# A change to a kernel

A Trainium2 kernel in Tile for eight cores. Each change is traced through the code before it is run; then its result is given, and at the end why.

## The inputs

From the reference program:

~~~python
D_MODEL = 1024
BATCH = 1
SEQ = 256
DEPTH = 2
HEAD_DIM = 64
MLA_HEADS = 6
MLA_NOPE = 64
MLA_ROPE = 32
MLA_V = 64
MLA_Q_RANK = 256
MLA_KV_RANK = 128
ROPE_THETA = 10000.0
MLA_Q_BLOCK = 128
MOBA_HEADS = 6
MOBA_BLOCK = 256
MOBA_TOPK = 3
MOBA_Q_CHUNK = 32
DIL_PATTERNS = ((128, 1), (512, 4), (2048, 16))
DIL_GROUP_HEADS = 4
DIL_HEADS = DIL_GROUP_HEADS * len(DIL_PATTERNS)
N_ALIBI = DIL_HEADS + MOBA_HEADS
N_BRANCHES = 3
D_FF = 2816
NORM_EPS = 1e-6
NEG_INF = -1e30
MLA_IN = MLA_Q_RANK + MLA_KV_RANK + MLA_ROPE
MOBA_IN = 3 * MOBA_HEADS * HEAD_DIM
DIL_IN = 3 * DIL_HEADS * HEAD_DIM
GATE_IN = N_BRANCHES * D_MODEL
IN_COLS = MLA_IN + MOBA_IN + DIL_IN + GATE_IN
MLA_OUT = MLA_HEADS * MLA_V
MOBA_OUT = MOBA_HEADS * HEAD_DIM
DIL_OUT = DIL_GROUP_HEADS * HEAD_DIM
kernel_name = 'hybrid_mla_moba_dilated_block'
_drawn_inputs = setup_float32
def setup_float32(seed: int = 0) -> dict:
    key = jax.random.key(0)
    ks = jax.random.split(key, 20)
    def nrm(k, shape, fan_in):
        return jax.random.normal(k, shape, jnp.float32) * (fan_in ** -0.5)
    def gain(k, shape):
        return 1.0 + 0.01 * jax.random.normal(k, shape, jnp.float32)
    return {
        'x': jax.random.normal(ks[0], (BATCH, SEQ, D_MODEL), jnp.float32),
        'ffn1_norm': gain(ks[1], (DEPTH, D_MODEL)),
        'ffn1_w_gate': nrm(ks[2], (DEPTH, D_MODEL, D_FF), D_MODEL),
        'ffn1_w_up': nrm(ks[3], (DEPTH, D_MODEL, D_FF), D_MODEL),
        'ffn1_w_down': nrm(ks[4], (DEPTH, D_FF, D_MODEL), D_FF),
        'mix_norm': gain(ks[5], (DEPTH, D_MODEL)),
        'w_in': nrm(ks[6], (DEPTH, D_MODEL, IN_COLS), D_MODEL),
        'q_norm': gain(ks[7], (DEPTH, MLA_Q_RANK)),
        'w_uq': nrm(ks[8], (DEPTH, MLA_Q_RANK, MLA_HEADS * (MLA_NOPE + MLA_ROPE)), MLA_Q_RANK),
        'kv_norm': gain(ks[9], (DEPTH, MLA_KV_RANK)),
        'w_ukv': nrm(ks[10], (DEPTH, MLA_KV_RANK, MLA_HEADS * (MLA_NOPE + MLA_V)), MLA_KV_RANK),
        'w_br_mla': nrm(ks[11], (DEPTH, MLA_OUT, D_MODEL), MLA_OUT),
        'w_br_moba': nrm(ks[12], (DEPTH, MOBA_OUT, D_MODEL), MOBA_OUT),
        'w_br_dil': nrm(ks[13], (DEPTH, DIL_OUT, D_MODEL), DIL_OUT),
        'w_out': nrm(ks[14], (DEPTH, D_MODEL, D_MODEL), D_MODEL),
        'ffn2_norm': gain(ks[15], (DEPTH, D_MODEL)),
        'ffn2_w_gate': nrm(ks[16], (DEPTH, D_MODEL, D_FF), D_MODEL),
        'ffn2_w_up': nrm(ks[17], (DEPTH, D_MODEL, D_FF), D_MODEL),
        'ffn2_w_down': nrm(ks[18], (DEPTH, D_FF, D_MODEL), D_FF),
        'final_norm': gain(ks[19], (D_MODEL,)),
    }
def setup_float32(seed=0):
    import zlib
    import numpy as np
    out = dict(_drawn_inputs(seed))
    spreads = {}
    factors = {'ffn1_norm': 8.0,
     'mix_norm': 8.0,
     'q_norm': 8.0,
     'kv_norm': 8.0,
     'ffn2_norm': 8.0,
     'final_norm': 5.682}
    for name, (base, spread) in spreads.items():
        noise = np.random.default_rng([zlib.crc32(name.encode()), seed]).standard_normal(out[name].shape)
        drawn = base * np.exp(spread * noise) if base else spread * noise
        out[name] = jnp.asarray(drawn.astype(out[name].dtype))
    for name, factor in factors.items():
        out[name] = (out[name] * factor).astype(out[name].dtype)
    return out
def setup_inputs():
    return {k: jnp.asarray(v).astype(jnp.bfloat16) for k, v in setup_float32(0).items()}
~~~

## The kernel

This version passes the check below. Parts that the changes do not touch are left out, as marked.

~~~python
import numpy as np
import ml_dtypes
import concourse.bass as bass
from concourse import mybir
F32 = mybir.dt.float32
F16 = mybir.dt.float16
BF = mybir.dt.bfloat16
I32 = mybir.dt.int32
A = mybir.AluOpType
AF = mybir.ActivationFunctionType
AX = mybir.AxisListType.X
NCORE = 8
GROUPS = [list(range(8))]
T = 128
STREAMS = (0, 1)
ALL8 = ("core_a", "core_b", "hbm")
EPS = 1e-6
ENGINES = {mybir.EngineType.PE, mybir.EngineType.Activation, mybir.EngineType.DVE, mybir.EngineType.Pool}
NEG = -1e30
def input_shard_spec():
    col = (None, None, ALL8)
    return {
        "ffn1_w_gate": col, "ffn1_w_up": col, "ffn1_w_down": col,
        "ffn2_w_gate": col, "ffn2_w_up": col, "ffn2_w_down": col,
        "w_br_mla": col, "w_br_moba": col, "w_br_dil": col, "w_out": col,
    }
class Cols:
    def __init__(self):
        self.n = 0
        self.at = {}
    def add(self, name, width):
        self.at[name] = (self.n, self.n + width)
        self.n += width
def _tables():
    bf = ml_dtypes.bfloat16
    slopes = (2.0 ** (-8.0 * np.arange(1, 19, dtype=np.float32) / 18)).astype(np.float32)
    pos = np.arange(256)
    dist = (pos[:, None] - pos[None, :]).astype(np.float32)
    cb = Cols()
    for n, w in (("iq", 384), ("ik2", 192), ("ik3", 64), ("ikr", 96), ("ikrr", 96), ("iv1", 192), ("iv4", 192), ("oq", 1), ("ok", 1),
                 ("bh0", 384), ("bl0", 384), ("bh1", 768), ("bl1", 768)):
        cb.add(n, w)
    cf = Cols()
    for n, w in (("fm", 1), ("epsz", 2), ("qs", 1), ("pen", 9), ("flag", 9), ("one", 8), ("rope", 1024)):
        cf.add(n, w)
    tb = np.zeros((8, 128, cb.n), np.float32)
    tf = np.zeros((8, 128, cf.n), np.float32)
    offs = np.zeros((8, 16), np.int32)
    inv = 10000.0 ** (-np.arange(0, 32, 2, dtype=np.float32) / 32)
    ang = pos[:, None].astype(np.float32) * inv[None, :]
    cos, sin = np.cos(ang).T.astype(np.float32), np.sin(ang).T.astype(np.float32)
    cos, sin = np.concatenate([cos, cos]), np.concatenate([sin, sin])
    for r in range(8):
        B = lambda n: tb[r][:, cb.at[n][0]:cb.at[n][1]]
        Fl = lambda n: tf[r][:, cf.at[n][0]:cf.at[n][1]]
        mla = r in (4, 5)
        for u in range(3):
            ok = dist >= 0
            if mla:
                b = np.where(ok, 0.0, NEG)
            else:
                if r < 4:
                    s = slopes[u * 4 + r]
                    ok = [ok & (dist <= 128), ok & (dist % 4 == 0), ok & (dist % 16 == 0)][u]
                else:
                    s = slopes[12 + 3 * (r - 6) + u]
                b = np.where(ok, -s * dist, NEG)
            b = b.astype(np.float32)
            hi = b.astype(bf).astype(np.float32)
            lo = np.where(b > -1e29, b - hi, 0.0)
            B("bh0")[:, u * 128:(u + 1) * 128] = hi[:128, :128]
            B("bl0")[:, u * 128:(u + 1) * 128] = lo[:128, :128]
            B("bh1")[:, u * 256:(u + 1) * 256] = hi[128:]
            B("bl1")[:, u * 256:(u + 1) * 256] = lo[128:]
        i64 = np.arange(64)
        i16 = np.arange(16)
        if not mla:
            iq = B("iq").reshape(128, 2, 3, 64)
# ... lines 79 to 127 left out
        if mla:
            offs[r, :7] = [0, step, 256, 192, 448, 288 * (r - 4), 384 * (r - 4)]
        else:
            offs[r, :7] = [q[0], step, k[0], v[2], v[0], 0, 0]
    return tb.astype(bf), tf, offs, cb.at, cf.at
def kernel(tc, ins, outs):
    nc = tc.nc
    tb_np, tf_np, offs_np, CB, CF = _tables()
    tb_d = nc.inline_tensor(tb_np, name="tabb")
    tf_d = nc.inline_tensor(tf_np, name="tabf")
    offs_d = nc.inline_tensor(offs_np, name="taboff")
    id_np = np.eye(128, dtype=np.float32)
# ... lines 140 to 142 left out
    with ExitStack() as es:
        cpool = es.enter_context(tc.sbuf_pool(name="const", bufs=1))
        wpool = es.enter_context(tc.sbuf_pool(name="w", bufs=1))
        rpool = es.enter_context(tc.sbuf_pool(name="recv", bufs=1))
        work = es.enter_context(tc.sbuf_pool(name="work", bufs=2))
        pp = es.enter_context(tc.psum_pool(name="ps", bufs=7))
        es.enter_context(tc.manual_schedule(engines=ENGINES))
        def psum(name):
            return pp.tile([128, 512], F32, name=name, tag="b")
        wbank = es.enter_context(tc.psum_pool(name="psw", bufs=1)).tile([128, 512], F32, name="wbank")
        ot_off = cpool.tile([1, 16], I32, name="ot")
        pid_a = nc.scalar.partition_id()
        nc.scalar.dma_start(out=ot_off[:], in_=offs_d[bass.ds(pid_a, 1), :])
        xo_in = cpool.tile([128, 2, 128], BF, name="xo_in")
# ... lines 157 to 160 left out
        def wdma(out, in_, us):
            i = nc.sync.dma_start(out=out, in_=in_)
            ins_ = i.ins
            if pace[0]:
                tot = 0.0
                for prev, c in reversed(chain):
                    tot += c
                    if tot >= 2.2:
                        tc.add_manual_dep(ins_, prev.name,
                                          mybir.DependencyInfo(mybir.DependencyClass.Sync, mybir.DependencyReason.DATA),
                                          reason="pace")
                        break
            chain.append((ins_, us))
            return i
        idb = cpool.tile([128, 128], BF, name="idb")
        idh = cpool.tile([128, 128], F16, name="idh")
        nrm1 = cpool.tile([16, 128], BF, name="nrm1")
        nrm = cpool.tile([46, 128], BF, name="nrm")
        tb = cpool.tile([128, tb_np.shape[2]], BF, name="tb")
        tf = cpool.tile([128, tf_np.shape[2]], F32, name="tf")
        xin = [work.tile([128, 1024], BF, name=f"xin{s}", tag="out_t") for s in STREAMS]
# ... lines 182 to 184 left out
        rows = {"ffn1_norm": 0}
# ... lines 186 to 193 left out
        def load_rest():
            for v in ("mix_norm", "ffn2_norm", "final_norm", "q_norm", "kv_norm"):
                src = ins[v].rearrange("(c f) -> c f", f=128) if v == "final_norm" else ins[v].rearrange("l (c f) -> (l c) f", f=128)
                k = src.shape[0]
                nc.sync.dma_start(out=nrm[rows[v] - 16:rows[v] - 16 + k, :], in_=src)
            pid = nc.sync.partition_id()
            wdma(tf[:], tf_d[bass.ds(pid, 1)].rearrange("o p f -> (o p) f"), 1.6)
            nc.sync.dma_start(out=xo_in[:], in_=x3[:, :, bass.ds(pid * 128, 128)])
            for c0, c1 in ((0, CB["bh0"][0]), (CB["bh0"][0], CB["bh1"][0]), (CB["bh1"][0], tb_np.shape[2])):
                wdma(tb[:, c0:c1], tb_d[bass.ds(pid, 1)].rearrange("o p f -> (o p) f")[:, c0:c1], (c1 - c0) / 1400)
            pace[0] = True
        W = [dict(), dict()]
        def load_ffn(l, f):
            wg = wpool.tile([128, 8, 352], BF, name="wg", tag="wg", bufs=3)
            wu = wpool.tile([128, 8, 352], BF, name="wu", tag="wu", bufs=3)
            wda = wpool.tile([128, 8, 2, 128], BF, name="wda", tag="wda", bufs=3)
            wdb = wpool.tile([96, 8, 128], BF, name="wdb", tag="wdb", bufs=3)
            g = ins[f"{f}_w_gate"][l].rearrange("(c p) d -> p c d", p=128)
            u = ins[f"{f}_w_up"][l].rearrange("(c p) d -> p c d", p=128)
            for c in range(0, 8, 4):
                wdma(wg[:, c:c + 4, :], g[:, c:c + 4, :], 1.1)
            if l == 0 and f == "ffn1":
                nc.sync.dma_start(out=idh[:], in_=idh_d[:, :])
            for c in range(0, 8, 4):
                wdma(wu[:, c:c + 4, :], u[:, c:c + 4, :], 1.1)
            if l == 0 and f == "ffn1":
                nc.sync.dma_start(out=xin[1][:], in_=x3[:, 1, :])
            d = ins[f"{f}_w_down"][l].rearrange("(r j) d -> r j d", r=8)
            for r in range(0, 8, 4):
                wdma(wda[:, r:r + 4], d[r:r + 4, :256].rearrange("r (p c) d -> p r c d", c=2), 0.8)
            wdma(wdb[:], d[:, 256:].rearrange("r p d -> p r d"), 1.1)
            if l == 0 and f == "ffn1":
                load_rest()
            W[l][f] = (wg, wu, wda, wdb)
        def tbs(n):
            return tb[:, CB[n][0]:CB[n][1]]
        def tfs(n, p0=0, p1=128):
            return tf[p0:p1, CF[n][0]:CF[n][1]]
        offs = []
        def load_tables():
            his = (1760, 256, 2528, 3808, 3296, 288, 384)
            v = [nc.sync.value_load(ot_off[0:1, i:i + 1], min_val=0, max_val=h) for i, h in enumerate(his)]
            q0, step, k0, v2, v0, uq, kv = v
            offs.extend([q0, q0 + step, q0 + step * 2, v2, k0, k0 + step, k0 + step * 2, v0, v0 + step, uq, kv])
        def load_mix(l):
            w = {}
            wuq = wpool.tile([128, 2, 288], BF, name="wuq", tag="wuq", bufs=2)
            wdma(wuq[:], ins["w_uq"][l].rearrange("(c p) d -> p c d", p=128)[:, :, bass.ds(offs[9], 288)], 0.43)
            wkv = wpool.tile([128, 3, 128], BF, name="wkv", tag="wkv", bufs=2)
            wdma(wkv[:].rearrange("p u e -> p (u e)"), ins["w_ukv"][l][:, bass.ds(offs[10], 384)], 0.3)
            w1 = wpool.tile([128, 8, 9, 64], BF, name="w1", tag="w1", bufs=2)
# ... lines 245 to 248 left out
            wgt = wpool.tile([128, 3, 8, 128], BF, name="wgt", tag="wgt", bufs=2)
            for b in range(3):
                wdma(wgt[:, b], wi[:, :, bass.ds(pid * 128 + (3872 + b * 1024), 128)], 1.46)
            bra = wpool.tile([128, 8, 128], BF, name="bra", tag="bra", bufs=2)
            brb = wpool.tile([64, 8, 128], BF, name="brb", tag="brb", bufs=2)
# ... lines 254 to 261 left out
            wo = wpool.tile([128, 8, 128], BF, name="wo", tag="wo", bufs=2)
# ... lines 263 to 265 left out
        def build_mix(l):
            w = W[l]["mix"]
            wuq, wkv = w["wuq"], w["wkv"]
            mq = wpool.tile([128, 2, 3, 64], F16, name="mq", tag="mq", bufs=2)
            mqr = wpool.tile([128, 2, 3, 32], F16, name="mqr", tag="mqr", bufs=2)
            mqrr = wpool.tile([128, 2, 3, 32], F16, name="mqrr", tag="mqrr", bufs=2)
            mk2 = wpool.tile([128, 3, 64], F16, name="mk2", tag="mk2", bufs=2)
            mv2 = wpool.tile([128, 3, 64], F16, name="mv2", tag="mv2", bufs=2)
            G = wpool.tile([128, 3], F32, name="G", tag="G", bufs=2)
            r = rows["q_norm"] + 2 * l
            nc.vector.tensor_scalar(G[:, 0:2], gT[:, r:r + 2], tfs("fm"), None, op0=A.mult)
            r = rows["kv_norm"] + l
            nc.vector.tensor_scalar(G[:, 2:3], gT[:, r:r + 1], tfs("fm"), None, op0=A.mult)
            iq = tbs("iq").rearrange("p (c u e) -> p c u e", c=2, u=3)
            for c in range(2):
                wq = wuq[:, c, :].rearrange("p (u e) -> p u e", u=3)
                nc.vector.scalar_tensor_tensor(mq[:, c], wq[:, :, 0:64], G[:, c:c + 1], iq[:, c], op0=A.mult, op1=A.add)
                nc.vector.tensor_scalar(mqr[:, c], wq[:, :, 64:96], G[:, c:c + 1], None, op0=A.mult)
            nc.vector.scalar_tensor_tensor(mk2[:], wkv[:, :, 0:64], G[:, 2:3],
                                           tbs("ik2").rearrange("p (u e) -> p u e", u=3), op0=A.mult, op1=A.add)
            nc.vector.tensor_scalar(mv2[:], wkv[:, :, 64:128], G[:, 2:3], None, op0=A.mult)
            m6 = mqr[:].rearrange("p c u e -> p (c u) e")
            r6 = mqrr[:].rearrange("p c u e -> p (c u) e")
            nc.vector.tensor_scalar(r6[:, :, 0:16], m6[:, :, 16:32], -1.0, None, op0=A.mult)
            nc.vector.tensor_copy(r6[:, :, 16:32], m6[:, :, 0:16])
            w.update(mq=mq, mqr=mqr, mqrr=mqrr, mk2=mk2, mv2=mv2)
        onesb = cpool.tile([128, 128], BF, name="onesb")
        nc.vector.memset(onesb[:], 1.0)
        onesh = cpool.tile([128, 128], F16, name="onesh")
        nc.vector.memset(onesh[:], 1.0)
        ones8 = cpool.tile([8, 1], F32, name="ones8")
        nc.vector.memset(ones8[:], 1.0 / 1024)
        eps8 = cpool.tile([128, 1], F32, name="eps8")
        nc.vector.memset(eps8[:], EPS / 8)
        mhalf = cpool.tile([128, 2], F32, name="mhalf")
        nc.vector.memset(mhalf[:], -0.5)
        id8 = cpool.tile([128, 128], F16, name="id8")
        id2 = cpool.tile([128, 128], F16, name="id2")
        xr = [[rpool.tile([128, 8, T], F16, name=f"xr{s}{i}") for i in range(2)] for s in STREAMS]
        sr = [[rpool.tile([128, 8], F32, name=f"sr{s}{i}") for i in range(2)] for s in STREAMS]
        hra = [rpool.tile([128, 8, 2, T], F16, name=f"hra{s}") for s in STREAMS]
        hrb = [rpool.tile([96, 8, T], F16, name=f"hrb{s}") for s in STREAMS]
        ara = [rpool.tile([128, 8, T], F16, name=f"ara{s}") for s in STREAMS]
        arb = [rpool.tile([64, 8, T], F16, name=f"arb{s}") for s in STREAMS]
        mr = [rpool.tile([128, 8, T], F16, name=f"mr{s}") for s in STREAMS]
        allr = [t[:] for s in STREAMS for t in (*xr[s], *sr[s], hra[s], hrb[s], ara[s], arb[s], mr[s])]
        xhi = [cpool.tile([128, T], F16, name=f"xhi{s}") for s in STREAMS]
        xlo = [cpool.tile([128, T], F16, name=f"xlo{s}") for s in STREAMS]
        KN = cpool.tile([64, 3, 256], F16, name="KN")
        KR = cpool.tile([96, 256], F16, name="KR")
        V = cpool.tile([128, 2, 192], F16, name="V")
        load_ffn(0, "ffn1")
        gps = pp.tile([128, 64], BF, name="gps", tag="b")
        gT = cpool.tile([128, 62], F32, name="gT")
        gown = cpool.tile([128, 7], F32, name="gown")
# ... lines 321 to 327 left out
        sem_i = [0]
        def bcast(dst, src, rep):
            sem = cc.sems[sem_i[0]]
            sem_i[0] += 1
            inc = cc.remote_dma_broadcast_einops(dst, src, remote_sem=sem, repeat=rep)
            cc.wait_inc(sem, inc, acquire=[dst])
        def keep_warm(n):
            for _ in range(n):
                nc.tensor.matmul(wbank[:, :128], lhsT=onesb[:], rhs=idb[:], start=True, stop=True)
        X = [None, None]
        R = [None, None]
        rcol = [None, None]
        def rstd_col(v, eps, k, name):
            r = work.tile([128, k], F32, name=f"rc{name}", tag=f"rc{name}", bufs=4)
            if eps is None:
                nc.vector.tensor_reduce(r[:], v, axis=AX, op=A.add)
            else:
                nc.vector.tensor_scalar(r[:], v, eps, None, op0=A.add)
            nc.gpsimd.tensor_tensor(r[:], r[:], mhalf[:, :k], op=A.pow)
            return r
        def stats_mm(s):
            pass
        def stats_col(s):
            rcol[s] = rstd_col(ST[s][:], None, 1, f"x{s}")
        def stats_spread(s):
            dg = work.tile([128, 128], F16, name="dgr", tag="dgr", bufs=3)
            nc.vector.tensor_scalar(dg[:], idh[:], rcol[s][:], None, op0=A.mult)
            o = psum("sp")
            nc.tensor.matmul(o[:, :T], lhsT=onesh[:], rhs=dg[:], start=True, stop=True)
            R[s] = work.tile([128, T], F32, name="R", tag="R", bufs=4)
            nc.scalar.copy(R[s][:], o[:, :T])
        QRs = [cpool.tile([96, 3, T], F16, name=f"QR{s}") for s in STREAMS]
        for s in STREAMS:
            nc.vector.memset(QRs[s][:], 0.0)
        ST = [None, None]
        xcount = [0, 0]
        def init_x(s):
            if s == 0:
                nc.tensor.transpose(gps[:, 0:16], nrm1[:], idb[:16, :16])
                nc.vector.tensor_copy(gT[:, 0:16], gps[:, 0:16])
            xg = xr[s][1]
            for hlf in range(2):
                xt = pp.tile([128, 4, T], BF, name="xt", tag="b")
                for c in range(4):
                    nc.tensor.transpose(xt[:, c, :], xin[s][:, (hlf * 4 + c) * 128:(hlf * 4 + c + 1) * 128], idb[:])
                if hlf == 0:
                    nc.vector.tensor_tensor(xg[:, 0:4, :], xt[:], gT[:, 0:4].unsqueeze(2).to_broadcast([128, 4, T]), op=A.mult)
                else:
                    for c in range(4):
                        nc.scalar.activation(xg[:, 4 + c, :], xt[:, c, :], AF.Copy, scale=gT[:, 4 + c:5 + c])
            X[s] = xg
        def init_stats(s):
            sqx = work.tile([128, 1024], BF, name="sqx", tag="sqx", bufs=1)
            ssc = work.tile([128, 1], F32, name="ssc", tag="ssc")
            nc.scalar.activation(sqx[:], xin[s][:], AF.Square, scale=1.0 / 32, accum_out=ssc[:])
            rcol[s] = rstd_col(ssc[:], EPS, 1, f"x{s}")
        def init_rest():
            nc.vector.tensor_scalar(id8[:], idh[:], 0.125, None, op0=A.mult)
            nc.vector.tensor_scalar(id2[:], idh[:], 2.0, None, op0=A.mult)
            for s in STREAMS:
                xp = pp.tile([128, T], BF, name="xp", tag="b")
# ... lines 389 to 391 left out
            gp2 = pp.tile([128, 64], BF, name="gp2", tag="b")
            nc.tensor.transpose(gp2[:, :46], nrm[:], idb[:46, :46])
            nc.vector.tensor_copy(gT[:, 16:62], gp2[:, :46])
            gsel = cpool.tile([128, 7, 8], F32, name="gsel")
# ... lines 396 to 398 left out
        def update_x(s, y, coef, grow):
            xs = work.tile([128, T], F16, name="xs", tag="xs", bufs=4)
            nc.vector.tensor_scalar(xs[:], y[:], gown[:, grow:grow + 1], coef, op0=A.mult, op1=A.mult)
            sq = work.tile([128, T], BF, name="sqo", tag="sqo", bufs=4)
            nc.scalar.activation(sq[:], y[:], AF.Square, scale=coef)
            i = xcount[s] % 2
            xcount[s] += 1
            bcast(xr[s][i][:], xs[:], "R p f -> S p R f")
            keep_warm(10)
            pst = psum("pst")
            nc.tensor.matmul(pst[:, 0:1], lhsT=sq[:], rhs=onesb[:, 0:1], start=True, stop=True)
            st = work.tile([128, 1], F32, name="st", tag="st", bufs=4)
            nc.scalar.activation(st[:], pst[:, 0:1], AF.Identity, bias=eps8[:], scale=1.0 / 1024)
            bcast(sr[s][i][:].unsqueeze(2), st[:], "R p f -> S p R f")
            X[s] = xr[s][i]
            ST[s] = sr[s][i]
            nc.scalar.activation(xhi[s][:], y[:], AF.Copy, scale=coef)
            nc.vector.scalar_tensor_tensor(xlo[s][:], y[:], coef, xhi[s][:], op0=A.mult, op1=A.subtract)
        def seed_y(s, ident):
            y = psum("y")[:, :T]
            nc.tensor.matmul(y[:], lhsT=ident[:], rhs=xhi[s][:], start=True, stop=False)
            nc.tensor.matmul(y[:], lhsT=ident[:], rhs=xlo[s][:], start=False, stop=False)
            return y
        U = [None, None]
        def up_gate(l, f, s, first=False):
            wg, wu, wda, wdb = W[l][f]
            x = X[s]
            pa, pu, pu2 = psum("pa"), psum("pu"), psum("pu2")
            def chunk(w, p, c, o):
                lh = w[:, :, 0:256].rearrange("p k (j c) -> p k c j", c=2)[:, :, c, :] if c < 2 else w[:, :, 256:352]
                for k in range(8):
                    nc.tensor.matmul(p[:128 if c < 2 else 96, o * T:(o + 1) * T], lhsT=lh[:, k, :], rhs=x[:, k, :],
                                     start=k == 0, stop=k == 7)
            chunk(wg, pa, 0, 0)
            if not first:
                stats_mm(s)
                stats_col(s)
            chunk(wg, pa, 1, 1)
            chunk(wg, pa, 2, 2)
            stats_spread(s)
            U[s] = (chunk, wu, pa, pu, pu2)
        def up_up(s):
            chunk, wu, pa, pu, pu2 = U[s]
            chunk(wu, pu, 0, 0)
            chunk(wu, pu, 1, 1)
            chunk(wu, pu2, 2, 0)
        def up_act(s):
            chunk, wu, pa, pu, pu2 = U[s]
            G = []
            for grp in range(2):
                nch, P, c0 = (2, 128, 0) if grp == 0 else (1, 96, 2)
                Rb = R[s][:P].unsqueeze(1).to_broadcast([P, nch, T])
                sh = [P, nch, T]
                av = work.tile(sh, F32, name="av", tag=f"av{grp}")
                th = work.tile(sh, F32, name="th", tag=f"th{grp}")
                ar = work.tile(sh, F32, name="ar", tag=f"ar{grp}")
                nc.vector.tensor_tensor(av[:], pa[:P, c0 * T:(c0 + nch) * T].rearrange("p (c t) -> p c t", c=nch), Rb, op=A.mult)
                nc.scalar.activation(th[:], av[:], AF.Tanh, scale=0.5)
                G.append((nch, P, Rb, av, th, ar))
            for grp in range(2):
                nch, P, Rb, av, th, ar = G[grp]
                nc.vector.tensor_tensor(ar[:], av[:], Rb, op=A.mult)
            U[s] = U[s] + (G,)
        def up_h(s):
            chunk, wu, pa, pu, pu2, G = U[s]
            for grp in range(2):
                nch, P, Rb, av, th, ar = G[grp]
                h = work.tile([P, nch, T], F16, name="h", tag=f"h{grp}")
                nc.vector.scalar_tensor_tensor(ar[:], th[:], 1.0, ar[:], op0=A.add, op1=A.mult)
                p = (pu if grp == 0 else pu2)[:P, :nch * T].rearrange("p (c t) -> p c t", c=nch)
                nc.vector.scalar_tensor_tensor(h[:], p, 1.0 / 32, ar[:], op0=A.mult, op1=A.mult)
                if grp == 0:
                    bcast(hra[s][:], h[:], "R p c f -> S p R c f")
                else:
                    bcast(hrb[s][:], h[:, 0, :], "R p f -> S p R f")
        def ffn_down(l, f, s, grow):
            wg, wu, wda, wdb = W[l][f]
            y = seed_y(s, id8)
            for c in range(2):
                for r in range(8):
                    nc.tensor.matmul(y[:], lhsT=wda[:, r, c, :], rhs=hra[s][:, r, c, :], start=False, stop=False)
            for r in range(8):
                nc.tensor.matmul(y[:], lhsT=wdb[:, r, :], rhs=hrb[s][:, r, :], start=False, stop=r == 7)
            update_x(s, y, 8.0, grow)
        st_ = [dict(), dict()]
        def mix_a(l, s):
            w = W[l]["mix"]
            x = X[s]
            w1 = w["w1"]
            za, zb = psum("za"), psum("zb")
            def chunk(c, b0):
                o = za[:, c * T:(c + 1) * T] if c < 3 else zb[:, (c - 3) * T:(c - 2) * T]
                for k in range(8):
                    nc.tensor.matmul(o, lhsT=w1[:, k, b0:b0 + 2, :].rearrange("p b e -> p (b e)"), rhs=x[:, k, :],
                                     start=k == 0, stop=k == 7)
            chunk(0, 0)
            stats_mm(s)
            stats_col(s)
            chunk(1, 2)
            chunk(2, 4)
            stats_spread(s)
            yield
            chunk(3, 6)
            chunk(4, 7)
            z = work.tile([128, 5, T], F16, name="z")
            nc.vector.tensor_tensor(z[:, 0:3, :], za[:, :3 * T].rearrange("p (c t) -> p c t", c=3),
                                    R[s][:].unsqueeze(1).to_broadcast([128, 3, T]), op=A.mult)
            sq = work.tile([128, 3, T], BF, name="zsq")
            nc.scalar.activation(sq[:], z[:, 0:3, :], AF.Square)
            nc.vector.tensor_tensor(z[:, 3:5, :], zb[:, :2 * T].rearrange("p (c t) -> p c t", c=2),
                                    R[s][:].unsqueeze(1).to_broadcast([128, 2, T]), op=A.mult)
            st_[s].update(z=z, sq=sq)
        def mix_c(l, s):
# ... lines 512 to 518 left out
            QN = work.tile([64, 3, T], F16, name="QN")
            nc.scalar.activation(QN[:].rearrange("p u t -> p (u t)"), q[:64, :3 * T], AF.Copy, scale=tfs("qs", 0, 64))
# ... lines 521 to 531 left out
            nc.tensor.matmul(vv[:, 193:194], lhsT=sq[:, 2, :], rhs=tbs("ok"), start=True, stop=True)
            rr = work.tile([128, 2], F32, name="rr", tag="rr", bufs=4)
            nc.vector.tensor_tensor(rr[:], vv[:, 192:194], tfs("epsz"), op=A.add)
            nc.gpsimd.tensor_tensor(rr[:], rr[:], mhalf[:], op=A.pow)
            for u in range(3):
                o = kk[:64, u * T:(u + 1) * T]
                nc.tensor.matmul(o, lhsT=w["mk2"][:, u, :], rhs=z[:, 2, :], start=True, stop=u < 2)
                if u == 2:
                    nc.tensor.matmul(o, lhsT=tbs("ik3")[:64], rhs=z[:64, 3, :], start=False, stop=True)
            rt = work.tile([96, 4, T], F16, name="ropet", tag="ropet", bufs=2)
            QR = QRs[s]
            nc.vector.tensor_tensor(rt[:].rearrange("p a t -> p (a t)"), qr[:96, :], tfs("rope", 0, 96)[:, s * 512:(s + 1) * 512], op=A.mult)
            for u in range(3):
                pu = slice(u * 32, u * 32 + 32)
                nc.vector.tensor_tensor(QR[pu, u, :], rt[pu, 0, :], rt[pu, 1, :], op=A.add)
            nc.vector.tensor_tensor(KR[:, ts], rt[:, 2, :], rt[:, 3, :], op=A.add)
            dk = work.tile([128, 128], F16, name="dk", tag="dgr", bufs=3)
            nc.vector.tensor_scalar(dk[:], idh[:], rr[:, 1:2], None, op0=A.mult)
            yield
            nc.tensor.matmul(kk[:64, 3 * T:4 * T], lhsT=onesh[:, :64], rhs=dk[:], start=True, stop=True)
            rks = work.tile([64, T], F32, name="rks", tag="rks")
            nc.scalar.copy(rks[:], kk[:64, 3 * T:4 * T])
            nc.vector.tensor_tensor(KN[:, :, ts], kk[:64, :3 * T].rearrange("p (u t) -> p u t", u=3),
                                    rks[:].unsqueeze(1).to_broadcast([64, 3, T]), op=A.mult)
            nc.scalar.activation(V[:, s, :], vv[:, :192], AF.Copy, scale=rr[:, 1:2])
            st_[s].update(QN=QN, QR=QR, rr=rr)
        def mix_gates(l, s):
            w = W[l]["mix"]
            pg = psum("pg")
            for b in range(3):
                for k in range(8):
                    nc.tensor.matmul(pg[:, b * T:(b + 1) * T], lhsT=w["wgt"][:, b, k, :], rhs=X[s][:, k, :], start=k == 0, stop=k == 7)
                yield
            gv = work.tile([128, 3, T], F32, name="gv", tag="gv")
            nc.vector.tensor_tensor(gv[:], pg[:, :3 * T].rearrange("p (c t) -> p c t", c=3),
                                    R[s][:].unsqueeze(1).to_broadcast([128, 3, T]), op=A.mult)
            nc.scalar.activation(gv[:], gv[:], AF.Tanh, scale=0.5)
            st_[s]["g"] = gv
        def mix_scores(l, s):
            Wd = T * (s + 1)
            QN, QR, rr = st_[s]["QN"], st_[s]["QR"], st_[s]["rr"]
            bh = tbs(f"bh{s}").rearrange("p (u k) -> p u k", u=3)
            bl = tbs(f"bl{s}").rearrange("p (u k) -> p u k", u=3)
            sc = [psum("sc0")] + ([psum("sc1")] if s else [])
            n0 = 2 if s else 3
            m = work.tile([128, 3], F32, name="m")
            def sl(u):
                return sc[u // n0][:, (u % n0) * Wd:(u % n0) * Wd + Wd]
            for u in range(3):
                nc.tensor.matmul(sl(u), lhsT=idb[:], rhs=bh[:, u, :], start=True, stop=False)
                nc.tensor.matmul(sl(u), lhsT=idb[:], rhs=bl[:, u, :], start=False, stop=False)
                nc.tensor.matmul(sl(u), lhsT=QR[:, u, :], rhs=KR[:, :Wd], start=False, stop=False)
                nc.tensor.matmul(sl(u), lhsT=QN[:, u, :], rhs=KN[:, u, :Wd], start=False, stop=True)
            nc.vector.tensor_reduce(m[:, 0:n0], sc[0][:, :n0 * Wd].rearrange("p (u k) -> p u k", u=n0), axis=AX, op=A.max)
            if s:
                nc.vector.tensor_reduce(m[:, 2:3], sc[1][:, :Wd].rearrange("p (u k) -> p u k", u=1), axis=AX, op=A.max)
            mm = work.tile([128, 3, 3], F32, name="mm")
            nc.vector.tensor_tensor(mm[:], m[:].unsqueeze(1).to_broadcast([128, 3, 3]),
                                    tfs("pen").rearrange("p (u v) -> p u v", u=3), op=A.add)
            nm = work.tile([128, 3], F32, name="nm")
            nc.vector.tensor_reduce(nm[:], mm[:], axis=AX, op=A.max, negate=True)
            nc.vector.tensor_scalar(nm[:], nm[:], rr[:, 0:1], None, op0=A.mult)
            p = work.tile([128, 3, 256], F16, name="p")
            den = work.tile([128, 3], F32, name="den")
            for u in range(3):
                nc.scalar.activation(p[:, u, :Wd], sl(u), AF.Exp, bias=nm[:, u:u + 1], scale=rr[:, 0:1], accum_out=den[:, u:u + 1])
            yield
            dd = work.tile([128, 3, 3], F32, name="dd")
            nc.vector.tensor_tensor(dd[:], den[:].unsqueeze(1).to_broadcast([128, 3, 3]),
                                    tfs("flag").rearrange("p (u v) -> p u v", u=3), op=A.mult)
            D = work.tile([128, 3], F32, name="D")
            nc.vector.tensor_reduce(D[:], dd[:], axis=AX, op=A.add)
            nc.vector.reciprocal(D[:], D[:])
            dg = work.tile([128, 3, 128], F16, name="dg")
            for u in range(3):
                nc.vector.tensor_scalar(dg[:, u, :], idh[:], D[:, u:u + 1], None, op0=A.mult)
            st_[s].update(p=p, dg=dg)
        def mix_pv(l, s):
            nb = s + 1
            p, dg = st_[s]["p"], st_[s]["dg"]
            pT = work.tile([128, 2, 3, T], F16, name="pT")
# ... lines 613 to 626 left out
            oa = work.tile([128, T], F16, name="oa")
            ob = work.tile([64, T], F16, name="ob")
# ... lines 629 to 632 left out
        def mix_br(l, s):
            w = W[l]["mix"]
            br, br2 = psum("br"), psum("br2")
            g = st_[s]["g"]
            t = work.tile([128, 3, T], F32, name="brt", tag="brt")
            mg = work.tile([128, T], F16, name="mg")
            for b, cores in ((0, (4, 5)), (1, (6, 7)), (2, (0, 1, 2, 3))):
                o = br[:, b * T:(b + 1) * T] if b < 2 else br2[:, :T]
                for i, r in enumerate(cores):
                    nc.tensor.matmul(o, lhsT=w["bra"][:, r, :], rhs=ara[s][:, r, :], start=i == 0, stop=False)
                for i, r in enumerate(cores):
                    nc.tensor.matmul(o, lhsT=w["brb"][:, r, :], rhs=arb[s][:, r, :], start=False, stop=i == len(cores) - 1)
            nc.vector.scalar_tensor_tensor(t[:, 0:2, :], g[:, 0:2, :], 1.0, br[:, :2 * T].rearrange("p (b t) -> p b t", b=2), op0=A.add, op1=A.mult)
            nc.vector.tensor_tensor(t[:, 0, :], t[:, 0, :], t[:, 1, :], op=A.add)
            nc.vector.scalar_tensor_tensor(t[:, 2, :], g[:, 2, :], 1.0, br2[:, :T], op0=A.add, op1=A.mult)
            nc.vector.tensor_tensor(mg[:], t[:, 0, :], t[:, 2, :], op=A.add)
            bcast(mr[s][:], mg[:], "R p f -> S p R f")
        def mix_out(l, s, grow):
            w = W[l]["mix"]
            y = seed_y(s, id2)
            for r in range(8):
                nc.tensor.matmul(y[:], lhsT=w["wo"][:, r, :], rhs=mr[s][:, r, :], start=False, stop=r == 7)
            update_x(s, y, 0.5, grow)
        def run(g):
            for _ in g:
                pass
        def ffn(l, f, grow, first=False, mid=None, late=None):
            up_gate(l, f, 0, first)
            up_up(0)
            if first:
                init_x(1)
            up_act(0)
            if first:
                init_stats(1)
            up_gate(l, f, 1, first)
            up_h(0)
            up_up(1)
            up_act(1)
            up_h(1)
            if mid:
                mid()
            ffn_down(l, f, 0, grow)
            ffn_down(l, f, 1, grow)
            if late:
                late()
        init_x(0)
        init_stats(0)
        for l in range(2):
            ffn(l, "ffn1", rows["mix_norm", l], first=l == 0, mid=init_rest if l == 0 else None,
                late=None)
            a0, a1 = mix_a(l, 0), mix_a(l, 1)
            g0, g1 = mix_gates(l, 0), mix_gates(l, 1)
            d0, d1 = mix_scores(l, 0), mix_scores(l, 1)
            e0, e1 = mix_pv(l, 0), mix_pv(l, 1)
            c0, c1 = mix_c(l, 0), mix_c(l, 1)
            def steps(g, n):
                for _ in range(n):
                    next(g)
            run(a0)
            next(a1)
            if l == 0:
                build_mix(0)
# ... lines 695 to 698 left out
            next(d0)
            next(c1)
            steps(g1, 2)
            run(c1)
            run(d0)
            next(e0)
            next(d1)
            run(e0)
            steps(g1, 1)
            run(g0)
            run(g1)
            keep_warm(24)
            run(d1)
            run(e1)
            mix_br(l, 0)
            keep_warm(12)
            mix_br(l, 1)
            for s in STREAMS:
                mix_out(l, s, rows["ffn2_norm", l])
            ffn(l, "ffn2", rows["ffn1_norm", 1] if l == 0 else rows["final"], mid=(lambda: build_mix(1)) if l == 0 else None)
        for s in STREAMS:
            stats_mm(s)
            stats_col(s)
            rs = rcol[s]
            ot = work.tile([128, 1024], BF, name="out_t", tag="out_t")
            for hlf in range(2):
                xt = pp.tile([128, 512], F16, name="xtf", tag="b")
# ... lines 726 to 733 left out
~~~

## The check

Each version is built for the chip and then run in the instruction-level simulator with its race detector on. The run must end, and the outputs must be finite and agree with the reference within bounds. A version can fail by a data race, a semaphore race, a deadlock, NaN or inf, wrong values, a read of memory that it has not written, or a refusal by the build. The simulator fills memory that was never written with NaN and refuses most reads of bytes that still belong to an earlier tile. Tile gives a tile its slot at its first write; tiles of one tag take their slots in the order in which the code first writes them, while other ready work may be reordered; a deadlock over slots is found when the kernel is built. The race detector takes semaphore waits and drains, with what follows from them, as order. Queue order serves between TensorE's matmuls and transposes, except in the row-tile case below; on another engine it does not order a compute instruction's write after an earlier compute instruction's read, whatever the distance. It also counts as data races, when nothing orders them, two engines on one PSUM bank and 32-partition quadrant, reads included; two matmuls from different row tiles of one tiling mode into one bank and quadrant; and two Pool instructions in which different Q7 cores both read or both write the same 16 partitions, the cores being counted from each operand's start partition. A wait on an engine's compute instruction covers its earlier compute instructions. Most reads of SBUF or PSUM bytes last written under another tensor's name are refused, padding included.

## Change 1, to the kernel above

~~~diff
--- before.py
+++ after.py
@@ -38,7 +38,7 @@
     dist = (pos[:, None] - pos[None, :]).astype(np.float32)
     cb = Cols()
     for n, w in (("iq", 384), ("ik2", 192), ("ik3", 64), ("ikr", 96), ("ikrr", 96), ("iv1", 192), ("iv4", 192), ("oq", 1), ("ok", 1),
-                 ("bh0", 384), ("bl0", 384), ("bh1", 768), ("bl1", 768)):
+                 ("mk0", 384), ("mk1", 768)):
         cb.add(n, w)
     cf = Cols()
     for n, w in (("fm", 1), ("epsz", 2), ("qs", 1), ("pen", 9), ("flag", 9), ("one", 8), ("rope", 1024)):
@@ -46,6 +46,7 @@
     tb = np.zeros((8, 128, cb.n), np.float32)
     tf = np.zeros((8, 128, cf.n), np.float32)
     offs = np.zeros((8, 16), np.int32)
+    ax = np.zeros((8, 4, 4, 384), np.float16)
     inv = 10000.0 ** (-np.arange(0, 32, 2, dtype=np.float32) / 32)
     ang = pos[:, None].astype(np.float32) * inv[None, :]
     cos, sin = np.cos(ang).T.astype(np.float32), np.sin(ang).T.astype(np.float32)
@@ -56,22 +57,27 @@
         mla = r in (4, 5)
         for u in range(3):
             ok = dist >= 0
-            if mla:
-                b = np.where(ok, 0.0, NEG)
-            else:
-                if r < 4:
-                    s = slopes[u * 4 + r]
-                    ok = [ok & (dist <= 128), ok & (dist % 4 == 0), ok & (dist % 16 == 0)][u]
-                else:
-                    s = slopes[12 + 3 * (r - 6) + u]
-                b = np.where(ok, -s * dist, NEG)
-            b = b.astype(np.float32)
-            hi = b.astype(bf).astype(np.float32)
-            lo = np.where(b > -1e29, b - hi, 0.0)
-            B("bh0")[:, u * 128:(u + 1) * 128] = hi[:128, :128]
-            B("bl0")[:, u * 128:(u + 1) * 128] = lo[:128, :128]
-            B("bh1")[:, u * 256:(u + 1) * 256] = hi[128:]
-            B("bl1")[:, u * 256:(u + 1) * 256] = lo[128:]
+            s = np.float32(0)
+            if r < 4:
+                s = slopes[u * 4 + r]
+                ok = [ok & (dist <= 128), ok & (dist % 4 == 0), ok & (dist % 16 == 0)][u]
+            elif not mla:
+                s = slopes[12 + 3 * (r - 6) + u]
+            mk = np.where(ok, 0.0, NEG)
+            B("mk0")[:, u * 128:(u + 1) * 128] = mk[:128, :128]
+            B("mk1")[:, u * 256:(u + 1) * 256] = mk[128:]
+            sh = np.float16(s)
+            sl = np.float16(s - np.float32(sh))
+            qc = slice(u * 128, (u + 1) * 128)
+            kc = slice(u * 256, (u + 1) * 256)
+            ka = ax[r].reshape(4, 2, 768)[:, 1]
+            for st in range(2):
+                ax[r, :2, st, qc] = pos[st * 128:(st + 1) * 128]
+                ax[r, 2, st, qc] = sh
+                ax[r, 3, st, qc] = sl
+            ka[0, kc] = -sh
+            ka[1, kc] = -sl
+            ka[2:, kc] = pos
         i64 = np.arange(64)
         i16 = np.arange(16)
         if not mla:
@@ -129,10 +135,11 @@
             offs[r, :7] = [0, step, 256, 192, 448, 288 * (r - 4), 384 * (r - 4)]
         else:
             offs[r, :7] = [q[0], step, k[0], v[2], v[0], 0, 0]
-    return tb.astype(bf), tf, offs, cb.at, cf.at
+    return tb.astype(bf), tf, offs, ax, cb.at, cf.at
 def kernel(tc, ins, outs):
     nc = tc.nc
-    tb_np, tf_np, offs_np, CB, CF = _tables()
+    tb_np, tf_np, offs_np, ax_np, CB, CF = _tables()
+    ax_d = nc.inline_tensor(ax_np, name="tabax")
     tb_d = nc.inline_tensor(tb_np, name="tabb")
     tf_d = nc.inline_tensor(tf_np, name="tabf")
     offs_d = nc.inline_tensor(offs_np, name="taboff")
@@ -172,6 +179,8 @@
                         break
             chain.append((ins_, us))
             return i
+        KT = cpool.tile([100, 3, 256], F16, name="KT")
+        QK = [cpool.tile([100, 3, T], F16, name=f"QK{s}") for s in STREAMS]
         idb = cpool.tile([128, 128], BF, name="idb")
         idh = cpool.tile([128, 128], F16, name="idh")
         nrm1 = cpool.tile([16, 128], BF, name="nrm1")
@@ -199,8 +208,11 @@
             pid = nc.sync.partition_id()
             wdma(tf[:], tf_d[bass.ds(pid, 1)].rearrange("o p f -> (o p) f"), 1.6)
             nc.sync.dma_start(out=xo_in[:], in_=x3[:, :, bass.ds(pid * 128, 128)])
-            for c0, c1 in ((0, CB["bh0"][0]), (CB["bh0"][0], CB["bh1"][0]), (CB["bh1"][0], tb_np.shape[2])):
+            for c0, c1 in ((0, CB["mk0"][0]), (CB["mk0"][0], tb_np.shape[2])):
                 wdma(tb[:, c0:c1], tb_d[bass.ds(pid, 1)].rearrange("o p f -> (o p) f")[:, c0:c1], (c1 - c0) / 1400)
+            for st in STREAMS:
+                nc.sync.dma_start(out=QK[st][96:100].rearrange("p u t -> p (u t)"), in_=ax_d[bass.ds(pid, 1), :, st, :].rearrange("o p f -> (o p) f"))
+            nc.sync.dma_start(out=KT[96:100].rearrange("p u t -> p (u t)"), in_=ax_d[bass.ds(pid, 1), :, 2:4, :].rearrange("o p a f -> (o p) (a f)"))
             pace[0] = True
         W = [dict(), dict()]
         def load_ffn(l, f):
@@ -311,8 +323,6 @@
         allr = [t[:] for s in STREAMS for t in (*xr[s], *sr[s], hra[s], hrb[s], ara[s], arb[s], mr[s])]
         xhi = [cpool.tile([128, T], F16, name=f"xhi{s}") for s in STREAMS]
         xlo = [cpool.tile([128, T], F16, name=f"xlo{s}") for s in STREAMS]
-        KN = cpool.tile([64, 3, 256], F16, name="KN")
-        KR = cpool.tile([96, 256], F16, name="KR")
         V = cpool.tile([128, 2, 192], F16, name="V")
         load_ffn(0, "ffn1")
         gps = pp.tile([128, 64], BF, name="gps", tag="b")
@@ -356,9 +366,6 @@
             nc.tensor.matmul(o[:, :T], lhsT=onesh[:], rhs=dg[:], start=True, stop=True)
             R[s] = work.tile([128, T], F32, name="R", tag="R", bufs=4)
             nc.scalar.copy(R[s][:], o[:, :T])
-        QRs = [cpool.tile([96, 3, T], F16, name=f"QR{s}") for s in STREAMS]
-        for s in STREAMS:
-            nc.vector.memset(QRs[s][:], 0.0)
         ST = [None, None]
         xcount = [0, 0]
         def init_x(s):
@@ -404,16 +411,22 @@
             i = xcount[s] % 2
             xcount[s] += 1
             bcast(xr[s][i][:], xs[:], "R p f -> S p R f")
-            keep_warm(10)
-            pst = psum("pst")
-            nc.tensor.matmul(pst[:, 0:1], lhsT=sq[:], rhs=onesb[:, 0:1], start=True, stop=True)
-            st = work.tile([128, 1], F32, name="st", tag="st", bufs=4)
-            nc.scalar.activation(st[:], pst[:, 0:1], AF.Identity, bias=eps8[:], scale=1.0 / 1024)
-            bcast(sr[s][i][:].unsqueeze(2), st[:], "R p f -> S p R f")
             X[s] = xr[s][i]
             ST[s] = sr[s][i]
-            nc.scalar.activation(xhi[s][:], y[:], AF.Copy, scale=coef)
-            nc.vector.scalar_tensor_tensor(xlo[s][:], y[:], coef, xhi[s][:], op0=A.mult, op1=A.subtract)
+            def rest():
+                pst = psum("pst")
+                nc.tensor.matmul(pst[:, 0:1], lhsT=sq[:], rhs=onesb[:, 0:1], start=True, stop=True)
+                st = work.tile([128, 1], F32, name="st", tag="st", bufs=4)
+                nc.scalar.activation(st[:], pst[:, 0:1], AF.Identity, bias=eps8[:], scale=1.0 / 1024)
+                bcast(sr[s][i][:].unsqueeze(2), st[:], "R p f -> S p R f")
+                nc.scalar.activation(xhi[s][:], y[:], AF.Copy, scale=coef)
+                nc.vector.scalar_tensor_tensor(xlo[s][:], y[:], coef, xhi[s][:], op0=A.mult, op1=A.subtract)
+            pend[s] = rest
+        pend = [None, None]
+        def flush(s):
+            if pend[s]:
+                pend[s]()
+                pend[s] = None
         def seed_y(s, ident):
             y = psum("y")[:, :T]
             nc.tensor.matmul(y[:], lhsT=ident[:], rhs=xhi[s][:], start=True, stop=False)
@@ -430,6 +443,7 @@
                     nc.tensor.matmul(p[:128 if c < 2 else 96, o * T:(o + 1) * T], lhsT=lh[:, k, :], rhs=x[:, k, :],
                                      start=k == 0, stop=k == 7)
             chunk(wg, pa, 0, 0)
+            flush(1 - s)
             if not first:
                 stats_mm(s)
                 stats_col(s)
@@ -475,6 +489,8 @@
             wg, wu, wda, wdb = W[l][f]
             y = seed_y(s, id8)
             for c in range(2):
+                if c == 1:
+                    flush(1 - s)
                 for r in range(8):
                     nc.tensor.matmul(y[:], lhsT=wda[:, r, c, :], rhs=hra[s][:, r, c, :], start=False, stop=False)
             for r in range(8):
@@ -492,6 +508,7 @@
                     nc.tensor.matmul(o, lhsT=w1[:, k, b0:b0 + 2, :].rearrange("p b e -> p (b e)"), rhs=x[:, k, :],
                                      start=k == 0, stop=k == 7)
             chunk(0, 0)
+            flush(1 - s)
             stats_mm(s)
             stats_col(s)
             chunk(1, 2)
@@ -516,8 +533,7 @@
             for u in range(3):
                 for c in range(2):
                     nc.tensor.matmul(q[:64, u * T:(u + 1) * T], lhsT=w["mq"][:, c, u, :], rhs=z[:, c, :], start=c == 0, stop=c == 1)
-            QN = work.tile([64, 3, T], F16, name="QN")
-            nc.scalar.activation(QN[:].rearrange("p u t -> p (u t)"), q[:64, :3 * T], AF.Copy, scale=tfs("qs", 0, 64))
+            nc.scalar.activation(QK[s][0:64].rearrange("p u t -> p (u t)"), q[:64, :3 * T], AF.Copy, scale=tfs("qs", 0, 64))
             for i, m in enumerate((w["mqr"], w["mqrr"])):
                 for c in range(2):
                     nc.tensor.matmul(qr[:96, i * T:(i + 1) * T], lhsT=m[:, c].rearrange("p u e -> p (u e)"), rhs=z[:, c, :],
@@ -539,22 +555,22 @@
                 if u == 2:
                     nc.tensor.matmul(o, lhsT=tbs("ik3")[:64], rhs=z[:64, 3, :], start=False, stop=True)
             rt = work.tile([96, 4, T], F16, name="ropet", tag="ropet", bufs=2)
-            QR = QRs[s]
             nc.vector.tensor_tensor(rt[:].rearrange("p a t -> p (a t)"), qr[:96, :], tfs("rope", 0, 96)[:, s * 512:(s + 1) * 512], op=A.mult)
             for u in range(3):
                 pu = slice(u * 32, u * 32 + 32)
-                nc.vector.tensor_tensor(QR[pu, u, :], rt[pu, 0, :], rt[pu, 1, :], op=A.add)
-            nc.vector.tensor_tensor(KR[:, ts], rt[:, 2, :], rt[:, 3, :], op=A.add)
+                nc.vector.tensor_tensor(QK[s][64:96, u, :], rt[pu, 0, :], rt[pu, 1, :], op=A.add)
+            nc.vector.tensor_tensor(KT[64:96, :, ts], rt[64:96, 2, :].unsqueeze(1).to_broadcast([32, 3, T]),
+                                    rt[64:96, 3, :].unsqueeze(1).to_broadcast([32, 3, T]), op=A.add)
+            yield
             dk = work.tile([128, 128], F16, name="dk", tag="dgr", bufs=3)
             nc.vector.tensor_scalar(dk[:], idh[:], rr[:, 1:2], None, op0=A.mult)
-            yield
             nc.tensor.matmul(kk[:64, 3 * T:4 * T], lhsT=onesh[:, :64], rhs=dk[:], start=True, stop=True)
             rks = work.tile([64, T], F32, name="rks", tag="rks")
             nc.scalar.copy(rks[:], kk[:64, 3 * T:4 * T])
-            nc.vector.tensor_tensor(KN[:, :, ts], kk[:64, :3 * T].rearrange("p (u t) -> p u t", u=3),
+            nc.vector.tensor_tensor(KT[0:64, :, ts], kk[:64, :3 * T].rearrange("p (u t) -> p u t", u=3),
                                     rks[:].unsqueeze(1).to_broadcast([64, 3, T]), op=A.mult)
             nc.scalar.activation(V[:, s, :], vv[:, :192], AF.Copy, scale=rr[:, 1:2])
-            st_[s].update(QN=QN, QR=QR, rr=rr)
+            st_[s].update(rr=rr)
         def mix_gates(l, s):
             w = W[l]["mix"]
             pg = psum("pg")
@@ -569,19 +585,16 @@
             st_[s]["g"] = gv
         def mix_scores(l, s):
             Wd = T * (s + 1)
-            QN, QR, rr = st_[s]["QN"], st_[s]["QR"], st_[s]["rr"]
-            bh = tbs(f"bh{s}").rearrange("p (u k) -> p u k", u=3)
-            bl = tbs(f"bl{s}").rearrange("p (u k) -> p u k", u=3)
+            rr = st_[s]["rr"]
+            mk = tbs(f"mk{s}").rearrange("p (u k) -> p u k", u=3)
             sc = [psum("sc0")] + ([psum("sc1")] if s else [])
             n0 = 2 if s else 3
             m = work.tile([128, 3], F32, name="m")
             def sl(u):
                 return sc[u // n0][:, (u % n0) * Wd:(u % n0) * Wd + Wd]
             for u in range(3):
-                nc.tensor.matmul(sl(u), lhsT=idb[:], rhs=bh[:, u, :], start=True, stop=False)
-                nc.tensor.matmul(sl(u), lhsT=idb[:], rhs=bl[:, u, :], start=False, stop=False)
-                nc.tensor.matmul(sl(u), lhsT=QR[:, u, :], rhs=KR[:, :Wd], start=False, stop=False)
-                nc.tensor.matmul(sl(u), lhsT=QN[:, u, :], rhs=KN[:, u, :Wd], start=False, stop=True)
+                nc.tensor.matmul(sl(u), lhsT=idb[:], rhs=mk[:, u, :], start=True, stop=False)
+                nc.tensor.matmul(sl(u), lhsT=QK[s][:, u, :], rhs=KT[:, u, :Wd], start=False, stop=True)
             nc.vector.tensor_reduce(m[:, 0:n0], sc[0][:, :n0 * Wd].rearrange("p (u k) -> p u k", u=n0), axis=AX, op=A.max)
             if s:
                 nc.vector.tensor_reduce(m[:, 2:3], sc[1][:, :Wd].rearrange("p (u k) -> p u k", u=1), axis=AX, op=A.max)
@@ -642,6 +655,7 @@
                     nc.tensor.matmul(o, lhsT=w["bra"][:, r, :], rhs=ara[s][:, r, :], start=i == 0, stop=False)
                 for i, r in enumerate(cores):
                     nc.tensor.matmul(o, lhsT=w["brb"][:, r, :], rhs=arb[s][:, r, :], start=False, stop=i == len(cores) - 1)
+            yield
             nc.vector.scalar_tensor_tensor(t[:, 0:2, :], g[:, 0:2, :], 1.0, br[:, :2 * T].rearrange("p (b t) -> p b t", b=2), op0=A.add, op1=A.mult)
             nc.vector.tensor_tensor(t[:, 0, :], t[:, 0, :], t[:, 1, :], op=A.add)
             nc.vector.scalar_tensor_tensor(t[:, 2, :], g[:, 2, :], 1.0, br2[:, :T], op0=A.add, op1=A.mult)
@@ -653,11 +667,16 @@
             for r in range(8):
                 nc.tensor.matmul(y[:], lhsT=w["wo"][:, r, :], rhs=mr[s][:, r, :], start=False, stop=r == 7)
             update_x(s, y, 0.5, grow)
+            if s == 0:
+                keep_warm(8)
+                flush(0)
         def run(g):
             for _ in g:
                 pass
-        def ffn(l, f, grow, first=False, mid=None, late=None):
+        def ffn(l, f, grow, first=False, mid=None, inner=None):
             up_gate(l, f, 0, first)
+            if inner:
+                inner()
             up_up(0)
             if first:
                 init_x(1)
@@ -673,13 +692,10 @@
                 mid()
             ffn_down(l, f, 0, grow)
             ffn_down(l, f, 1, grow)
-            if late:
-                late()
         init_x(0)
         init_stats(0)
         for l in range(2):
-            ffn(l, "ffn1", rows["mix_norm", l], first=l == 0, mid=init_rest if l == 0 else None,
-                late=None)
+            ffn(l, "ffn1", rows["mix_norm", l], first=l == 0, mid=init_rest if l == 0 else None)
             a0, a1 = mix_a(l, 0), mix_a(l, 1)
             g0, g1 = mix_gates(l, 0), mix_gates(l, 1)
             d0, d1 = mix_scores(l, 0), mix_scores(l, 1)
@@ -688,6 +704,7 @@
             def steps(g, n):
                 for _ in range(n):
                     next(g)
+            b0, b1 = mix_br(l, 0), mix_br(l, 1)
             run(a0)
             next(a1)
             if l == 0:
@@ -698,25 +715,27 @@
             steps(g0, 3)
             next(d0)
             next(c1)
-            steps(g1, 2)
-            run(c1)
+            steps(g1, 1)
             run(d0)
             next(e0)
+            run(c1)
             next(d1)
             run(e0)
-            steps(g1, 1)
+            steps(g1, 2)
             run(g0)
             run(g1)
-            keep_warm(24)
+            next(b0)
             run(d1)
+            next(e1)
+            run(b0)
             run(e1)
-            mix_br(l, 0)
-            keep_warm(12)
-            mix_br(l, 1)
-            for s in STREAMS:
-                mix_out(l, s, rows["ffn2_norm", l])
-            ffn(l, "ffn2", rows["ffn1_norm", 1] if l == 0 else rows["final"], mid=(lambda: build_mix(1)) if l == 0 else None)
+            keep_warm(8)
+            mix_out(l, 0, rows["ffn2_norm", l])
+            run(b1)
+            ffn(l, "ffn2", rows["ffn1_norm", 1] if l == 0 else rows["final"], mid=(lambda: build_mix(1)) if l == 0 else None,
+                inner=lambda: mix_out(l, 1, rows["ffn2_norm", l]))
         for s in STREAMS:
+            flush(1 - s)
             stats_mm(s)
             stats_col(s)
             rs = rcol[s]
~~~

### Trace

1. The diff, hunk by hunk.
 - `_tables`: bias tables `bh*`/`bl*` become masks `mk0`/`mk1`. A new fp16 `ax` [8,4,4,384] holds position and slope rows.
 - `kernel`: adds `ax_d` and new const tiles `KT` [100,3,256] and `QK[s]` [100,3,128]. `KN`, `KR` and `QRs` with its memsets go.
 - `load_rest`: `tb` loads in two pieces; three DMAs fill partitions 96 to 99 of `QK` and `KT`.
 - `update_x`: broadcasts x at once, and defers `pst`, `st`, the `sr` broadcast, `xhi` and `xlo` into `pend[s]`.
 - `flush` calls appear in `up_gate`, `ffn_down`, `mix_a`, `mix_out` (s = 0 only) and the tail.
 - `mix_c` writes `QK`/`KT`; `mix_scores` issues two matmuls per unit.
 - `mix_br` becomes a generator. `ffn` swaps `late` for `inner`. The layer loop is reordered, and `mix_out(l, 1)` moves into ffn2's `inner`.

2. Do the bias rows give the old bias? For slope s = sh + sl, row products are pos_q·(-sh) + pos_q·(-sl) + sh·pos_k + sl·pos_k = -s(pos_q - pos_k). Positions up to 255 are exact in fp16. The `sl` residue of a small slope can be an fp16 subnormal, spaced about 6e-8; times 255 the loss is below about 1.5e-5. On MLA cores s = 0. Masked cells still hold -1e30. The values close.

3. Shapes of the DMAs: `ax_d[ds(pid,1), :, st, :]` is 1×4×384 and lands on `QK[st][96:100]`, 4×(3·128). The `2:4` slice is 4×768 and lands on `KT[96:100]`, 4×(3·256). `ax[r].reshape(4, 2, 768)[:, 1]` is a view of indices 2 and 3, so `ka[...]` writes through to `ax`. Both sides agree.

4. Are all 100 rows of `QK` and `KT` written before `mix_scores`? The copy with `scale=tfs("qs", 0, 64)` writes `QK` rows 0-63, the three adds write rows 64-95 for u = 0, 1, 2, and the DMA writes 96-99. For `KT`, `KT[0:64, :, ts]`, `KT[64:96, :, ts]` and the DMA do the same. Stream 0 reads only `:128` of `KT`, which `c0` writes; stream 1 reads 256 after `run(c1)`. No hole remains, so the removed memset of `QRs` is not missed.

5. Are the operands legal? Both inputs of `rt[pu, 0, :]`, `rt[pu, 1, :]` start in one quadrant, and for `KT` both start at 64, so the VectorE two-quadrant hazard is absent. The score matmul contracts over 100 partitions from 0 on both sides. The old code contracted blocks of `KR` at 0, 32 and 64 for u = 0, 1, 2; the new code uses only the block at 64. That requires the three rope key copies to agree; the lines that build `ikr` and the relevant part of `mix_c` are left out, so this stays open.

6. Generator counts. `mix_gates` yields three times: g0 takes 3 steps, g1 takes 1 then 2, then `run` finishes each. `mix_br` yields once: `next(b0)` follows `run(g0)` and `run(e0)`, so `st_[0]["g"]` exists. `run(b1)` follows `run(e1)` and `run(g1)`. PSUM slots in the mix: at `next(d1)` the two `pg`, two score banks and whatever `mix_pv` holds are live. Part of `mix_pv` is left out, so no exact total can be formed, but four of seven are counted.

7. Now the deferred part, layer 0. In ffn1 `ffn_down(0)` finds `pend[1]` empty and its `update_x` sets `pend[0]`. `ffn_down(1)` at c = 1 runs `flush(0)`, so `sr[0][0]` is broadcast; then `pend[1]` is set with `xcount[1]` going 0 to 1, so `ST[1] = sr[1][0]`. In `mix_a(0, 0)`, `flush(1)` broadcasts `sr[1][0]` before `next(a1)` reaches `stats_col(1)`. Both streams are served here.

8. Mix output, layer 0. `mix_out(0, 0)` calls `update_x(0, ...)` and then `flush(0)`: `sr[0][1]` is broadcast. In ffn2, `up_gate(0, "ffn2", 0)` calls `flush(1)`, but `pend[1]` is None, since `mix_out(0, 1)` has not been called. `stats_col(0)` reads `sr[0][1]`, which is written. Good so far.

9. Then `inner()` calls `mix_out(0, 1, ...)`. Its `update_x` takes i = 1 % 2 = 1, broadcasts `xr[1][1]`, sets `X[1] = xr[1][1]` and `ST[1] = sr[1][1]`, and stores `pend[1] = rest`. Its tail is `if s == 0:`, so nothing is flushed. Does anything flush stream 1 before its statistics are read? The following calls are `up_up(0)` and `up_act(0)`, neither with a flush, then `up_gate(0, "ffn2", 1)`.

10. In that call s = 1, so `flush(1 - s)` is `flush(0)`; `pend[0]` was emptied in step 8, so it does nothing. `first` is False, so `stats_col(1)` runs `rstd_col(ST[s][:], None, 1, ...)`: a VectorE `tensor_reduce` of `sr[1][1]`. The only printed writer of that tile is the line `bcast(sr[s][i][:].unsqueeze(2), st[:], ...)` inside the pending `rest`. It is called first at `flush(1 - s)` inside `ffn_down(0, "ffn2", 0)`, at c = 1, long after.

11. Could an earlier value sit in `sr[1][1]`? Stream 1 has had one earlier `update_x`, with i = 0, which wrote `sr[1][0]`. `sr11` is its own tile in `rpool`, with `bufs=1` and its own name. So this is the first use in the run. Lines 321 to 327, after `allr`, are left out; an unseen initialisation there is not assumed. A zero fill would send zero through the power of -0.5 and produce a non-finite scale instead.

12. Could the schedule or the wait save the read? The read is traced before the write, so any dependency Tile draws makes the write wait for the read. VectorE is in `ENGINES` of `manual_schedule`, and the semaphore wait for this broadcast is in the later `bcast`. No wait for `sr[1][1]` stands before the reduce, so the fault does not depend on timing.

13. Could a remote core's `sr[1][1]` write race with that read first? A sender reaches `rest` only after the c = 0 matmuls over `hra[0]`, which need every core's `h` of `up_h(0)`. On each core those VectorE instructions stand behind the `dg` scaling, which waits for GpSimd's power and so for the reduce. The remote write therefore comes later, leaving the premature read itself.

14. Remaining places. In ffn2 slots live around `up_gate(1)` are `y` of stream 1, `pa`, `pu`, `pu2` of stream 0, the new `pa` and `sp`: six of seven, and `up_h(0)` frees three before `up_up(1)`. `xhi[1]` is written by the flush in `ffn_down(0)` before `seed_y(1)`. In the tail, `flush(1)` comes before `stats_col(1)`. Layer 1 repeats step 10 with an old, stale `sr[1][1]`, which would be a wrong statistic.

15. Weighing. The premature read in layer 0's ffn2 is certain on every schedule and is met before the stale statistic of layer 1. Its nature is a read of unwritten memory; NaN in the scale would be the same fault seen one step later. The forecast is a failure by reading `sr[1][1]` before any broadcast has filled it.

Verdict before the run: it reads memory that it has not written, or goes out of bounds (chance of passing: 4 in 100).

### Result

The version read memory that it had not written, or went out of bounds.

~~~text
concourse.bass_interp.WorkerFailure: Worker process crashed during simulation: 1 (exit code 1), 2 (exit code 1), 3 (exit code 1), 4 (exit code 1), 5 (exit code 1), 6 (exit code 1), 7 (exit code 1), 8 (exit code 1)
Worker 1 raised RuntimeError: Attempt to read data for sbuf tensor sr11_154 (id: 33) accessed memory that's uninitialized
(The other workers' errors are in this exception's `raised`, and on stderr.)
~~~

## Trying a fix

Steps 9 and 10 found it: `sr11_154` is `sr[1][1]`, and all eight workers crashed, with worker 1's error printed. A repair must run `pend[1]` before `stats_col(1)` in ffn2. `up_gate` flushes only `1 - s`; flushing its own stream there too keeps the deferral.

~~~diff
--- before.py
+++ after.py
@@ -445,4 +445,5 @@
             chunk(wg, pa, 0, 0)
             flush(1 - s)
+            flush(s)
             if not first:
                 stats_mm(s)
~~~

`flush(1)` now broadcasts `sr[1][1]` before the reduce in layer 0, and `sr[1][0]` in layer 1; elsewhere the added call finds nothing pending. At that point `y` of stream 1, `pa`, `pu`, `pu2` of stream 0, the new `pa` and `pst` take at most six of seven PSUM slots, and `y` is freed earlier than before. The number of broadcasts stays. What remains is a fault that the early crash hid, such as rope key copies that differ or a race in the reordered mix; neither seems likely. Chance of passing: 84 in 100.

The patched version passed the check.

The run confirms that flushing stream 1 in its own `up_gate` cures the fault; the patched version was not run on a chip. The deferral past `chunk(wg, pa, 0, 0)` stays, so only the further delay until `ffn_down` is given up, which the reduce cannot allow. Flushing stream 1 at the end of `mix_out`, as for stream 0, would also do, with less deferral. The run compared values too, and neither risk named in the forecast appeared.

## Why change 1 failed

The wait that `bcast` announces binds this core's later accesses of the acquired buffer, not its earlier ones, so the `bcast` must stand before the reduce. Before the change, `update_x` broadcast the statistics in the same call that set `ST[s]`. A chip would be harmed too (not run): the reduce would take whatever bytes lie in SBUF as the eight cores' statistics, and in layer 1 the values left from layer 0.

The trace in hindsight. Steps 9 and 10 decided it, and step 11's count of `update_x` calls names the right tile. Step 11's hedge about the left-out lines 321 to 327 is settled: the message shows that no initialisation reached the tile before the read.

Step 14's "six of seven" is one too many: `up_act(0)` makes the last read of stream 0's `pa` before `up_gate` of stream 1, which leaves `y`, `pu`, `pu2`, the new `pa` and `sp`, five of seven, and `up_h(0)` then frees two, not three. The conclusion that the slots suffice there is not harmed.

Step 14 also says "an old, stale `sr[1][1]`", which is false: before layer 1's `mix_out` stream 1 has had four updates (ffn1, mix and ffn2 of layer 0, and ffn1 of layer 1), so i = 4 % 2 = 0 and the stale tile is `sr[1][0]`, last filled with the statistics of layer 0's ffn2. The forecast does not rest on these two details.

Step 5's open doubt, the three rope key copies, rests on left-out lines. The failing run did not settle it; the patched version keeps those lines and its outputs agree with the reference, so the copies likely agree. Step 6's slot count was left incomplete because part of `mix_pv` is left out; the patched version was built without a deadlock over slots.

To carry over. When part of a function is deferred into a closure, list for each caller and each stream the flush that runs before the first read of what the closure writes; a flush of the other stream's slot does not count.
